# SSM intra-chunk decay matrices: masked prefix matmuls replaced by cumulative-sum rows staged in DRAM, broadcast back by DMA and exponentiated with a per-partition bias

A Trainium2 kernel in Tile, reviewed for correctness before it was run.

## The reference

~~~python
import math
import jax, jax.numpy as jnp
from jax import lax
import numpy as np
D_MODEL = 1024
BATCH = 1
SEQ = 512
DEPTH = 2
CHUNK = 64
N_A_LAYERS = DEPTH // 2
N_B_LAYERS = DEPTH - N_A_LAYERS
SSM_EXPAND = 2
D_INNER = SSM_EXPAND * D_MODEL
SSM_HEAD_DIM = 64
SSM_HEADS = D_INNER // SSM_HEAD_DIM
SSM_GROUPS = 8
SSM_HEADS_PER_GROUP = SSM_HEADS // SSM_GROUPS
D_STATE = 128
D_CONV = 4
CONV_DIM = D_INNER + 2 * SSM_GROUPS * D_STATE
D_IN_PROJ = 2 * D_INNER + 2 * SSM_GROUPS * D_STATE + SSM_HEADS
DT_MIN = 1e-3
DT_MAX = 1e-1
SB_HEADS = 16
SB_HEAD_DIM = D_MODEL // SB_HEADS
SB_WIDTH = SB_HEADS * SB_HEAD_DIM
Q_BLOCK = 128
D_FF = 4 * D_MODEL
DEEPNORM_ALPHA = (2 * DEPTH) ** 0.25
DEEPNORM_BETA = (8 * DEPTH) ** -0.25
LN_EPS = 1e-5
RMS_EPS = 1e-5
kernel_name = "ssd_stickbreak_yoco_deepnorm_trunk"
def layer_norm(x, g, b):
    xf = x.astype(jnp.float32)
    mu = jnp.mean(xf, axis=-1, keepdims=True)
    var = jnp.mean(jnp.square(xf - mu), axis=-1, keepdims=True)
    return ((xf - mu) * lax.rsqrt(var + LN_EPS) * g.astype(jnp.float32) + b.astype(jnp.float32)).astype(x.dtype)
def causal_depthwise_conv(u, w, b):
    c = u.shape[-1]
    y = lax.conv_general_dilated(
        u, w[:, None, :], window_strides=(1,), padding=[(D_CONV - 1, 0)],
        dimension_numbers=("NWC", "WIO", "NWC"), feature_group_count=c)
    return y + b
def segsum(a):
    t = a.shape[-1]
    cs = jnp.cumsum(a, axis=-1)
    diff = cs[..., :, None] - cs[..., None, :]
    mask = jnp.tril(jnp.ones((t, t), dtype=bool))
    return jnp.where(mask, diff, -jnp.inf)
def ssd_chunked_scan(x, da, bm, cm):
    b, l, h, p = x.shape
    c = l // CHUNK
    g, r, n = SSM_GROUPS, SSM_HEADS_PER_GROUP, D_STATE
    xc = x.reshape(b, c, CHUNK, g, r, p)
    bc = bm.reshape(b, c, CHUNK, g, n)
    cc = cm.reshape(b, c, CHUNK, g, n)
    a = da.astype(jnp.float32).reshape(b, c, CHUNK, g, r).transpose(0, 1, 3, 4, 2)
    a_cs = jnp.cumsum(a, axis=-1)
    decay_mat = jnp.exp(segsum(a))
    cb = jnp.einsum("bclgn,bcsgn->bcgls", cc, bc)
    y_diag = jnp.einsum("bcgls,bcgrls,bcsgrp->bclgrp", cb, decay_mat, xc)
    decay_states = jnp.exp(a_cs[..., -1:] - a_cs)
    states = jnp.einsum("bclgn,bcgrl,bclgrp->bcgrpn", bc, decay_states, xc).astype(jnp.float32)
    block_decay = jnp.exp(a_cs[..., -1])
    def step(carry, inp):
        s_c, d_c = inp
        return carry * d_c[..., None, None] + s_c, carry
    init = jnp.zeros((b, g, r, p, n), jnp.float32)
    _, prev = lax.scan(step, init, (jnp.moveaxis(states, 1, 0), jnp.moveaxis(block_decay, 1, 0)))
    prev = jnp.moveaxis(prev, 0, 1)
    y_off = jnp.einsum("bclgn,bcgrpn,bcgrl->bclgrp", cc, prev, jnp.exp(a_cs))
    return (y_diag + y_off).reshape(b, l, h, p).astype(x.dtype)
def mamba2_mixer(u, w_in, conv_w, conv_b, dt_bias, a_log, d_skip, norm_w, w_out):
    b, l, _ = u.shape
    zxbcdt = u @ w_in
    z = zxbcdt[..., :D_INNER]
    xbc = zxbcdt[..., D_INNER:D_INNER + CONV_DIM]
    dt_raw = zxbcdt[..., D_INNER + CONV_DIM:]
    xbc = jax.nn.silu(causal_depthwise_conv(xbc, conv_w, conv_b))
    xs = xbc[..., :D_INNER]
    bm = xbc[..., D_INNER:D_INNER + SSM_GROUPS * D_STATE].reshape(b, l, SSM_GROUPS, D_STATE)
    cm = xbc[..., D_INNER + SSM_GROUPS * D_STATE:].reshape(b, l, SSM_GROUPS, D_STATE)
    dt = jax.nn.softplus((dt_raw + dt_bias).astype(jnp.float32))
    a = -jnp.exp(a_log.astype(jnp.float32))
    xh = xs.reshape(b, l, SSM_HEADS, SSM_HEAD_DIM)
    y = ssd_chunked_scan(xh * dt[..., None].astype(xh.dtype), dt * a, bm, cm)
    y = (y + xh * d_skip[:, None]).reshape(b, l, D_INNER)
    yg = (y * jax.nn.silu(z)).astype(jnp.float32).reshape(b, l, SSM_GROUPS, D_INNER // SSM_GROUPS)
    yg = yg * lax.rsqrt(jnp.mean(jnp.square(yg), axis=-1, keepdims=True) + RMS_EPS)
    y = (yg.reshape(b, l, D_INNER) * norm_w.astype(jnp.float32)).astype(u.dtype)
    return y @ w_out
def shared_kv(h, w_k, w_v):
    b, l, _ = h.shape
    k = (h @ w_k).reshape(b, l, SB_HEADS, SB_HEAD_DIM).transpose(0, 2, 1, 3)
    v = (h @ w_v).reshape(b, l, SB_HEADS, SB_HEAD_DIM).transpose(0, 2, 1, 3)
    return k, v
def stick_breaking_attention(u, w_q, k, v, w_o):
    b, l, _ = u.shape
    q = (u @ w_q).reshape(b, l, SB_HEADS, SB_HEAD_DIM).transpose(0, 2, 1, 3) * (SB_HEAD_DIM ** -0.5)
    nb = l // Q_BLOCK
    kb = jnp.moveaxis(k.reshape(b, SB_HEADS, nb, Q_BLOCK, SB_HEAD_DIM), 2, 0)
    vb = jnp.moveaxis(v.reshape(b, SB_HEADS, nb, Q_BLOCK, SB_HEAD_DIM), 2, 0)
    idx = jnp.arange(Q_BLOCK)
    diag_mask = idx[None, :] < idx[:, None]
    later = (idx[:, None] > idx[None, :]).astype(jnp.float32)
    outs = []
    for i in range(nb):
        qi = q[:, :, i * Q_BLOCK:(i + 1) * Q_BLOCK]
        def step(carry, inp, qi=qi):
            acc, o = carry
            kj, vj, is_diag = inp
            z = jnp.einsum("bhqd,bhkd->bhqk", qi, kj).astype(jnp.float32)
            valid = jnp.logical_or(jnp.logical_not(is_diag), diag_mask)
            lo = jnp.where(valid, jax.nn.log_sigmoid(-z), 0.0)
            after = jnp.einsum("bhqj,js->bhqs", lo, later) + acc[..., None]
            logw = jnp.where(valid, z + lo + after, -jnp.inf)
            o = o + jnp.einsum("bhqk,bhkd->bhqd", jnp.exp(logw).astype(vj.dtype), vj).astype(jnp.float32)
            acc = acc + jnp.sum(lo, axis=-1)
            return (acc, o), None
        init = (jnp.zeros((b, SB_HEADS, Q_BLOCK), jnp.float32),
                jnp.zeros((b, SB_HEADS, Q_BLOCK, SB_HEAD_DIM), jnp.float32))
        xs = (kb[:i + 1][::-1], vb[:i + 1][::-1], jnp.arange(i + 1) == 0)
        (_, o_i), _ = lax.scan(step, init, xs)
        outs.append(o_i.astype(u.dtype))
    o = jnp.concatenate(outs, axis=2)
    o = o.transpose(0, 2, 1, 3).reshape(b, l, SB_WIDTH)
    return o @ w_o
def squared_relu_mlp(h, w1, w2):
    return jnp.square(jax.nn.relu(h @ w1)) @ w2
def setup_inputs(seed: int = 0) -> dict:
    key = jax.random.key(seed)
    ks = jax.random.split(key, 20)
    f32 = jnp.float32
    def nrm(k, shape, scale):
        return jax.random.normal(k, shape, f32) * scale
    x = nrm(ks[0], (BATCH, SEQ, D_MODEL), 1.0)
    ssm_w_in = nrm(ks[1], (N_A_LAYERS, D_MODEL, D_IN_PROJ), D_MODEL ** -0.5)
    ssm_conv_w = jax.random.uniform(ks[2], (N_A_LAYERS, D_CONV, CONV_DIM), f32, -0.5, 0.5)
    ssm_conv_b = nrm(ks[3], (N_A_LAYERS, CONV_DIM), 0.02)
    dt = jnp.exp(jax.random.uniform(ks[4], (N_A_LAYERS, SSM_HEADS), f32)
                 * (math.log(DT_MAX) - math.log(DT_MIN)) + math.log(DT_MIN))
    dt = jnp.maximum(dt, 1e-4)
    ssm_dt_bias = dt + jnp.log(-jnp.expm1(-dt))
    ssm_a_log = jnp.log(jax.random.uniform(ks[5], (N_A_LAYERS, SSM_HEADS), f32, 1.0, 16.0))
    ssm_d = 1.0 + nrm(ks[6], (N_A_LAYERS, SSM_HEADS), 0.1)
    ssm_norm_w = 1.0 + nrm(ks[7], (N_A_LAYERS, D_INNER), 0.1)
    ssm_w_out = nrm(ks[8], (N_A_LAYERS, D_INNER, D_MODEL), D_INNER ** -0.5 * DEEPNORM_BETA)
    sb_w_k = nrm(ks[9], (D_MODEL, SB_WIDTH), D_MODEL ** -0.5)
    sb_w_v = nrm(ks[10], (D_MODEL, SB_WIDTH), D_MODEL ** -0.5 * DEEPNORM_BETA)
    sb_w_q = nrm(ks[11], (N_B_LAYERS, D_MODEL, SB_WIDTH), D_MODEL ** -0.5)
    sb_w_o = nrm(ks[12], (N_B_LAYERS, SB_WIDTH, D_MODEL), SB_WIDTH ** -0.5 * DEEPNORM_BETA)
    mlp_w1 = nrm(ks[13], (DEPTH, D_MODEL, D_FF), D_MODEL ** -0.5)
    mlp_w2 = nrm(ks[14], (DEPTH, D_FF, D_MODEL), D_FF ** -0.5 * DEEPNORM_BETA)
    ln_mix_g = 1.0 + nrm(ks[15], (DEPTH, D_MODEL), 0.05)
    ln_mix_b = nrm(ks[16], (DEPTH, D_MODEL), 0.02)
    ln_mlp_g = 1.0 + nrm(ks[17], (DEPTH, D_MODEL), 0.05)
    ln_mlp_b = nrm(ks[18], (DEPTH, D_MODEL), 0.02)
    return {"x": x, "ssm_w_in": ssm_w_in, "ssm_conv_w": ssm_conv_w, "ssm_conv_b": ssm_conv_b,
            "ssm_dt_bias": ssm_dt_bias, "ssm_a_log": ssm_a_log, "ssm_d": ssm_d,
            "ssm_norm_w": ssm_norm_w, "ssm_w_out": ssm_w_out, "sb_w_k": sb_w_k, "sb_w_v": sb_w_v,
            "sb_w_q": sb_w_q, "sb_w_o": sb_w_o, "mlp_w1": mlp_w1, "mlp_w2": mlp_w2,
            "ln_mix_g": ln_mix_g, "ln_mix_b": ln_mix_b, "ln_mlp_g": ln_mlp_g, "ln_mlp_b": ln_mlp_b}
def reference(x, ssm_w_in, ssm_conv_w, ssm_conv_b, ssm_dt_bias, ssm_a_log, ssm_d, ssm_norm_w,
              ssm_w_out, sb_w_k, sb_w_v, sb_w_q, sb_w_o, mlp_w1, mlp_w2,
              ln_mix_g, ln_mix_b, ln_mlp_g, ln_mlp_b):
    h = x
    k = v = None
    for layer in range(DEPTH):
        if layer < N_A_LAYERS:
            i = layer
            mix = mamba2_mixer(h, ssm_w_in[i], ssm_conv_w[i], ssm_conv_b[i], ssm_dt_bias[i],
                               ssm_a_log[i], ssm_d[i], ssm_norm_w[i], ssm_w_out[i])
        else:
            if layer == N_A_LAYERS:
                k, v = shared_kv(h, sb_w_k, sb_w_v)
            j = layer - N_A_LAYERS
            mix = stick_breaking_attention(h, sb_w_q[j], k, v, sb_w_o[j])
        h = layer_norm(DEEPNORM_ALPHA * h + mix, ln_mix_g[layer], ln_mix_b[layer])
        h = layer_norm(DEEPNORM_ALPHA * h + squared_relu_mlp(h, mlp_w1[layer], mlp_w2[layer]),
                       ln_mlp_g[layer], ln_mlp_b[layer])
    return h
_drawn_inputs = setup_inputs
def setup_inputs(seed=0):
    import zlib
    import numpy as np
    out = dict(_drawn_inputs(seed))
    spreads = {}
    factors = {'ssm_conv_b': 4.123}
    for name, (base, spread) in spreads.items():
        noise = np.random.default_rng([zlib.crc32(name.encode()), seed]).standard_normal(out[name].shape)
        drawn = base * np.exp(spread * noise) if base else spread * noise
        out[name] = __import__('jax').numpy.asarray(drawn.astype(out[name].dtype))
    for name, factor in factors.items():
        out[name] = (out[name] * factor).astype(out[name].dtype)
    return out
~~~

## The kernel before

This version passed the check below.

Parts that the change does not touch are left out, as marked.

~~~python
from contextlib import ExitStack
import numpy as np
import concourse.bacc as _bacc
import concourse.bass as bass
import concourse.tile as tile
from concourse import bass_utils, mybir
from concourse._compat import with_exitstack
from concourse.masks import make_identity
F32 = mybir.dt.float32
F32R = mybir.dt.float32r
AF = mybir.ActivationFunctionType
ALU = mybir.AluOpType
PSUM = bass.MemoryType.PSUM
P = 128
T = 512
D = 1024
KD = D // P
NT = T // P
DI = 2048
G = 8
H = 32
HP = 64
NS = 128
FF = 4096
AH = 16
ALPHA = (2 * 2) ** 0.25
LN_EPS = 1e-5
RMS_EPS = 1e-5
@with_exitstack
def trunk(ctx: ExitStack, tc: tile.TileContext, io):
    nc = tc.nc
    cp = ctx.enter_context(tc.tile_pool(name="cp", bufs=1))
    ap = ctx.enter_context(tc.tile_pool(name="ap", bufs=5))
    wp = ctx.enter_context(tc.tile_pool(name="wp", bufs=4))
    lp = ctx.enter_context(tc.tile_pool(name="lp", bufs=2))
    ps = ctx.enter_context(tc.tile_pool(name="ps", bufs=4, space=PSUM))
    def psum(tag, shape, name):
        return ps.tile(shape, F32, tag=tag, name=name, bufs=4)
    def act_tile(name, dt=F32, shape=(P, KD, T)):
        return ap.tile(list(shape), dt, tag="act", name=name, bufs=5)
    def act_pair(name):
        return act_tile(name + "h", F32R), act_tile(name + "l", F32R)
    def f(x):
        return x.bitcast(F32)
    nc.scalar.preload_act_table_set("natural_log_exp_and_others")
    mhalf = cp.tile([P, 1], F32, name="mhalf")
    cw = cp.tile([P, 32, 4], F32, name="cw")
    cb_ = cp.tile([P, 32], F32, name="cbias")
    hv = cp.tile([P, 3, H], F32, name="hv")
    nw = cp.tile([P, 16], F32, name="nw")
    ones_r = cp.tile([P, P], F32R, name="ones_r")
    one = f(ones_r)
    nc.vector.memset(one, 1.0)
    warm = psum("bg", [P, 4, P], "warm")
    for _ in range(14):
        nc.tensor.matmul(warm, ones_r, ones_r.unsqueeze(1).to_broadcast([P, 4, P]), start=True, stop=True)
    ident = cp.tile([P, P], F32, name="ident")
    make_identity(nc, ident)
    tri_le = cp.tile([P, P], F32R, name="tri_le")
    nc.gpsimd.affine_select(tri_le, one, pattern=[[1, P]], compare_op=ALU.is_ge, fill=0.0,
                            base=0, channel_multiplier=-1)
    tri_gt = cp.tile([P, P], F32R, name="tri_gt")
    nc.gpsimd.affine_select(tri_gt, one, pattern=[[-1, P]], compare_op=ALU.is_gt, fill=0.0,
                            base=0, channel_multiplier=1)
    none_r = cp.tile([P, P], F32R, name="none_r")
    nc.vector.tensor_scalar(none_r, one, -1.0, None, ALU.mult)
    ntri_ge = cp.tile([P, P], F32R, name="ntri_ge")
    nc.gpsimd.affine_select(ntri_ge, f(none_r), pattern=[[-1, P]], compare_op=ALU.is_ge, fill=0.0,
                            base=0, channel_multiplier=1)
    nc.gpsimd.memset(mhalf, -0.5)
    stream = []
    marks = []
    for g in range(G):
        if g == 0:
            stream += [io["w_bc"][0, 0], io["w_bc"][0, 1], io["w_x"][0], io["w_x"][1]]
        if g + 1 < G:
            stream += [io["w_bc"][g + 1, 0], io["w_bc"][g + 1, 1]]
        stream += [io["w_z"][g, 0], io["w_z"][g, 1]]
        if g + 1 < G:
            stream += [io["w_x"][2 * g + 2], io["w_x"][2 * g + 3]]
        if g % 4 == 3:
            stream += [io["w_so"][g // 4, n, i] for n in range(2) for i in range(4)]
    M_ORDER = (0, 4, 1, 5, 2, 6, 3, 7)
    def w1_tile(layer, i):
        return io["w1"][layer, 8 * (i // 8) + M_ORDER[i % 8]]
# ... lines 86 to 123 left out
    taken = [0]
    extra = [None, 0, 0, True, 0]
    alt = {}
    sums = {}
    depth = [2]
    def emit_w():
# ... lines 130 to 137 left out
        def fetch(src, tag=None):
            if tag is not None:
                raw = pool.tile([P, 1024], F32, tag=tag, name=f"{tag}{i}", bufs=2)
            elif pool is not None and i % (2 + rb) >= 2:
                raw = pool.tile([P, 1024], F32, tag="rawx", name=f"wr{i}", bufs=rb)
            else:
                raw = wp.tile([P, 1024], F32, tag="raw", name=f"wr{i}", bufs=2)
            nc.sync.dma_start(raw, src)
            return raw
        item = stream[i]
# ... lines 148 to 164 left out
        else:
            hi = px.tile([P, 1024], F32R, tag="hi" + sfx, name=f"wh{i}", bufs=b)
            lo = px.tile([P, 1024], F32R, tag="lo" + sfx, name=f"wl{i}", bufs=b)
        nc.scalar.copy(hi, raw)
        eng = nc.gpsimd if extra[3] and i % 4 == 1 else nc.vector
        eng.tensor_sub(lo, raw, f(hi))
        ready.append((hi, lo))
    def prefetch(n):
        while len(ready) < min(len(stream), taken[0] + n):
            emit_w()
    def load_w(src):
# ... lines 176 to 179 left out
        return ready[i]
    def mm3(out, a, b, start, stop, skip=False):
        nc.tensor.matmul(out, a[0], b[0], start=start, stop=False, skip_group_check=skip)
        nc.tensor.matmul(out, a[0], b[1], start=False, stop=False, skip_group_check=skip)
        return nc.tensor.matmul(out, a[1], b[0], start=False, stop=stop, skip_group_check=skip)
    def proj(out, w, r, c0=0, c1=T):
        for _ in proj_steps(out, w, r, c0, c1):
# ... lines 187 to 228 left out
    def tok_out(name, act, srcs, v, first, tags, groups=None, after=None):
        nk = srcs.shape[1]
        for n in range(2):
            pts = [psum(tags[n], [P, T], f"{name}_{n}{t}") for t in range(NT)]
            ws = [None] * nk
            def step(i, t):
# ... lines 235 to 244 left out
            for i in range(nk - tail):
                for t in range(NT):
                    step(i, t)
            for gi, grp in enumerate(groups if last else [(t,) for t in range(NT)]):
                for i in range(nk - tail, nk):
                    if pend is not None and i - nk + tail == 1:
# ... lines 251 to 272 left out
    class Norm:
        def __init__(self, v, idx, name, final=False):
            self.v, self.idx, self.name, self.final = v, idx, name, final
            self.sums = idx % 2 == 1
            self.rs = lp.tile([P, NT], F32, tag="rs", name=f"{name}_rs", bufs=2)
            if self.sums:
                x = lp.tile([P, NT, 14], F32, tag="sums", name=f"{name}_sums", bufs=1)
                self.sm, self.nm, self.sq = x[:, :, 0:2], x[:, :, 2:3], x[:, :, 4:6]
                self.junk = None
            else:
                self.st = lp.tile([P, NT, 2, 6], F32, tag="st", name=f"{name}_st", bufs=1)
                self.mv = lp.tile([P, NT, 2], F32, tag="mv", name=f"{name}_mv", bufs=1)
# ... lines 285 to 295 left out
        def __call__(self, grp):
# ... lines 297 to 313 left out
            def shift(t, c0, c1, w):
# ... lines 315 to 317 left out
                else:
                    nc.vector.scalar_tensor_tensor(vs, vs, self.mv[:, t, 0:1], w, ALU.subtract, ALU.mult)
            def scale(t, c0, c1, b):
                vs = v[:, t, c0:c1]
                self.end = nc.vector.scalar_tensor_tensor(vs, vs, self.rs[:, t:t + 1], b, ALU.mult, ALU.add)
# ... lines 323 to 336 left out
        def turn(self, grp):
# ... lines 338 to 345 left out
            for mm in range(KD // 2):
                pt = psum("bg", [P, 2, w], f"{nm}_b{mm}{t0}")
                for j in range(2):
                    m = 2 * mm + j
                    for t in grp:
                        nc.tensor.transpose(pt[:, j, (t - t0) * P:(t - t0 + 1) * P], v[:, t, m * P:(m + 1) * P], ident)
                ms = slice(2 * mm, 2 * mm + 2)
                cs = slice(t0 * P, t1 * P)
                nc.scalar.copy(hh[:, ms, cs], pt)
                nc.vector.tensor_sub(hl[:, ms, cs], pt, f(hh[:, ms, cs]))
    PAIRS = [(0, 1), (2, 3)]
    M0 = 4
    def mlp_first(layer, ln, ws):
        ws = ws + [load_w(w1_tile(layer, m)) for m in range(len(ws), M0)]
        pts = [psum("mm", [P, T], f"f1_{layer}0{m}") for m in range(M0)]
        for c in range(2):
            for m in range(M0):
                proj(pts[m], ws[m], ln.hl, c * 256, c * 256 + 256)
        return pts
    def mlp(layer, ln, nxt, pts):
        v, h_ = ln.v, ln.hl
        W = P * 2
        rows = {1: (2, 3), 2: (0, 1)}
        cols = {1: slice(W, 2 * W), 2: slice(0, W)}
        started = set()
        with tc.tile_pool(name=f"mlp{layer}", bufs=1, reuse_waits="tile") as mp:
            extra[:] = [mp, 2, 0, False, marks[1 + 2 * layer]]
            depth[0] = 4
            def add(row, n, pts, stats=False, js=(0, 1)):
                for j in js:
                    t = rows[row][j]
                    vs = v[:, t, n * T:(n + 1) * T]
                    if (t, n) not in started:
                        started.add((t, n))
                        nc.vector.scalar_tensor_tensor(vs, vs, ALPHA, pts[j], ALU.mult, ALU.add)
                    elif stats:
                        nc.vector.scalar_tensor_tensor(vs, vs, 1.0, pts[j], ALU.mult, ALU.add,
                                                       accum_out=nxt.sm[:, t, n:n + 1])
                    else:
                        nc.vector.tensor_add(vs, pts[j], vs)
            for q in range(4):
                last = q == 3
                R = act_tile(f"r{layer}{q}")
                L = act_tile(f"l{layer}{q}", F32R).rearrange("p (a k) (b t) -> p a (k b) t", a=4, b=2)
                def part(nm):
                    return mp.tile([P, 4, W], F32R, tag=nm, name=f"{nm}{layer}{q}")
                A = {nm: (part("h" + nm), L[:, i] if i < 4 else part("l" + nm))
                     for i, nm in enumerate(("P1", "P5", "P6", "P7", "P2", "P3", "P4"))}
                def evac(m, pt):
                    r = R[:, m, :]
                    nc.scalar.activation(r, pt, AF.Relu)
                    nc.scalar.activation(r, r, AF.Square)
                def prepare(c):
                    ks, k2 = slice(2 * c, 2 * c + 2), slice(4 + 2 * c, 6 + 2 * c)
                    a11, a21, a12, a22 = R[:, ks, cols[1]], R[:, ks, cols[2]], R[:, k2, cols[1]], R[:, k2, cols[2]]
                    s1, s2 = (mp.tile([P, 2, W], F32, tag=nm, name=f"{nm}{layer}{q}{c}") for nm in ("u1", "u2"))
                    def split(nm, src):
                        h, l = (x[:, ks, :] for x in A[nm])
                        nc.scalar.copy(h, src)
                        nc.vector.tensor_sub(l, src, f(h))
                    split("P1", a11)
# ... lines 407 to 416 left out
                for i in range(8):
                    if q == 0 and i < M0:
                        pt = pts[i]
                    else:
                        w = load_w(w1_tile(layer, 8 * q + i))
                        pt = psum("mm", [P, T], f"f1_{layer}{q}{i}")
                        proj(pt, w, h_)
                    evac(M_ORDER[i], pt)
# ... lines 425 to 427 left out
                def bank(tag, nm):
                    return [psum(tag, [P, T], f"{nm}{layer}{q}{j}") for j in range(2)]
                def product(nm, pts, start=True, js=(0, 1), mid=None, ws=None):
                    ah, al = A[nm]
                    ws = {} if ws is None else ws
                    for s in range(2):
# ... lines 434 to 437 left out
                        for kk in range(2):
                            k, c = 2 * s + kk, slice(kk * T, (kk + 1) * T)
                            for j in js:
                                x = slice(j * P, (j + 1) * P)
                                end = mm3(pts[j], (ah[:, k, x], al[:, k, x]), (ws[s][0][:, c], ws[s][1][:, c]),
                                          start and k == 0, k == 3, skip=True)
                    return ws, end
                def by_token(nm, pts, then):
                    ws, end = product(nm, pts, False, (0,))
                    then(0)
                    with tc.issue_after(end.ins):
                        product(nm, pts, False, (1,), None, ws)
                    then(1)
                X = bank("bg", "X")
                product("P1", X)
                add(1, 0, X)
                Y = bank("bg", "Y")
                product("P5", Y)
                add(2, 1, Y)
                product("P6", X, False)
                add(1, 1, X)
                if last:
# ... lines 460 to 463 left out
                Z = bank("mm", "Z")
                product("P4", Z)
                add(2, 0, Z)
                if last:
                    def row2(j):
                        add(2, 0, X, True, (j,))
                        add(2, 1, X, True, (j,))
                        if nxt.final:
                            nxt((rows[2][j],))
                    def row1(j):
                        add(1, 1, Y, True, (j,))
                        nxt((rows[1][j],))
                    by_token("P7", X, row2)
                else:
                    product("P7", X, False)
                    add(2, 0, X)
                    add(2, 1, X)
                Z = bank("mm", "V")
                if last and not nxt.final:
                    nxt(rows[2])
                    with tc.issue_after(nxt.end.ins):
                        product("P2", Z)
                        add(1, 0, Z, True)
                        product("P3", Y, False, mid=lambda: nxt.turn(rows[2]))
                        add(1, 1, Y, True)
                        nxt(rows[1])
                        nxt.turn(rows[1])
                    continue
                product("P2", Z)
# ... lines 493 to 495 left out
                else:
                    product("P3", Y, False)
                    add(1, 1, Y)
        extra[:] = [None, 0, 0, False, 0]
        depth[0] = 2
    def ssm(sp, nxt_ln):
        x_h, x_l = act_pair("x_")
        def load_dt():
            raw = wp.tile([P, 1024], F32, tag="raw", name="wdt", bufs=2)[:, :KD * H]
            nc.sync.dma_start(raw, io["w_dt"])
            raw = raw.rearrange("p (k h) -> p k h", k=KD)
            w = [wp.tile([P, 1024], F32R, tag=t, name=f"wdt{t}", bufs=4) for t in ("hi", "lo")]
            wv = [x.rearrange("p (k h) -> p k h", k=KD) for x in w]
            for x in w:
                nc.gpsimd.memset(f(x), 0.0)
            nc.scalar.copy(wv[0][:, :, :H], raw)
            nc.vector.tensor_sub(wv[1][:, :, :H], raw, f(wv[0][:, :, :H]))
            return w
        xf = act_tile("xf")
        for i, (k0, k1) in enumerate(((0, 1), (1, 2), (2, 4), (4, 6), (6, 8))):
            nc.sync.dma_start(xf[:, k0:k1, :], io["xT"][:, k0:k1, :])
            if i == 0:
                wdt = load_dt()
# ... lines 519 to 521 left out
            for k in range(k0, k1):
                nc.scalar.copy(x_h[:, k, :], xf[:, k, :])
                nc.vector.tensor_sub(x_l[:, k, :], xf[:, k, :], f(x_h[:, k, :]))
        nc.scalar.dma_start(hv, io["hvec"].partition_broadcast(P))
        nc.scalar.dma_start(cw, io["conv_w"])
        nc.scalar.dma_start(cb_, io["conv_b"])
        nc.scalar.dma_start(nw, io["norm_w"])
        x_ = (x_h, x_l)
        CH = [P, NT, H]
        B4 = [P, 2, 4, HP]
        S4 = [P, 4, P]
        def pair(name, shape, tag, bufs):
            return tuple(sp.tile(shape, F32R, tag=tag + s, name=name + s, bufs=bufs) for s in "hl")
        def small(name, dt=F32):
            return sp.tile(CH, dt, name=name)
        def tmp(name):
            return sp.tile([P, T], F32, tag="xt", name=name, bufs=2).rearrange("p (a c h) -> p a c h", a=4, c=NT)
        dt = small("dt")
        da_h = small("da_h", F32R)
        da_l = small("da_l", F32R)
        E = small("E")
        bdec = small("bdec")
        dec_s = small("dec_s")
        def time_steps():
            w = wdt
            pd = psum("mm", [P, T], "pdt")
            proj(pd, w, x_)
            dT = sp.tile([P, T], F32, tag="cacc", name="dT", bufs=3)
            nc.scalar.copy(dT, pd)
            pdt = psum("bg", [P, NT, P], "pdtt")
            for t in range(NT):
                nc.tensor.transpose(pdt[:, t, :], dT[:, t * P:(t + 1) * P], ident)
            t1, t2 = tmp("dtt1"), tmp("dtt2")
            u, e, den, q = t1[:, 0], t1[:, 1], t1[:, 2], t1[:, 3]
            nc.vector.tensor_tensor(u, pdt[:, :, :H], hv[:, 0, :].unsqueeze(1).to_broadcast(CH), op=ALU.add)
            nc.scalar.activation(e, u, AF.Abs)
            nc.scalar.activation(e, e, AF.Exp, scale=-1.0)
            nc.vector.tensor_scalar(den, e, 2.0, None, ALU.add)
            nc.vector.reciprocal(den, den)
            nc.vector.tensor_mul(e, e, den)
            nc.vector.tensor_mul(q, e, e)
            nc.vector.tensor_scalar(den, q, 1.0 / 15.0, None, ALU.mult)
            for n in range(6, 0, -1):
                nc.vector.scalar_tensor_tensor(den, den, 1.0 / (2 * n + 1), q, ALU.add, ALU.mult)
            nc.vector.scalar_tensor_tensor(e, den, 1.0, e, ALU.add, ALU.mult)
            nc.vector.tensor_scalar(u, u, 0.0, None, ALU.max)
            nc.vector.scalar_tensor_tensor(dt, e, 2.0, u, ALU.mult, ALU.add)
            ea = t2[:, 0, 0, :]
            nc.scalar.activation(ea, hv[:, 1, :], AF.Exp)
            da = t2[:, 1]
            nc.vector.scalar_tensor_tensor(da, dt, -1.0, ea.unsqueeze(1).to_broadcast(CH), ALU.mult, ALU.mult)
            nc.vector.tensor_copy(da_h, da)
            nc.vector.tensor_sub(da_l, da, f(da_h))
            pa = psum("bg", CH, "pacs")
            pt_ = psum("bg", CH, "ptot")
            for o, l in ((pa, tri_le), (pt_, ones_r)):
                nc.tensor.matmul(o, l, da_h, start=True, stop=False)
                nc.tensor.matmul(o, l, da_l, start=False, stop=True)
            nc.scalar.activation(E, pa, AF.Exp)
            nc.scalar.activation(bdec, pt_, AF.Exp)
            dd = t2[:, 2]
            nc.scalar.copy(dd, pa)
            nc.vector.tensor_tensor(dd, pt_, dd, op=ALU.subtract)
            nc.scalar.activation(dec_s, dd, AF.Exp)
        batch = {"silu": [], "exp": []}
        def table_order(kind, ins):
            for other in batch["exp" if kind == "silu" else "silu"]:
                tc.add_manual_dep(ins.ins, other.ins.name,
                                  mybir.DependencyInfo(mybir.DependencyClass.NoSync, mybir.DependencyReason.DATA),
                                  reason="activation table order")
            batch[kind].append(ins)
        def conv(pt, ch, name):
            acc = sp.tile([P, T], F32, tag="cacc", name=f"ca_{name}", bufs=3)
            nc.scalar.activation(acc, pt, AF.Identity, bias=cb_[:, ch:ch + 1], scale=cw[:, ch, 3:4])
            for s in range(1, 4):
                nc.vector.scalar_tensor_tensor(acc[:, s:], pt[:, :T - s], cw[:, ch, 3 - s:4 - s], acc[:, s:],
                                               ALU.mult, ALU.add)
            table_order("silu", nc.scalar.activation(acc, acc, AF.Silu))
            return acc
        def v4(t):
# ... lines 602 to 607 left out
        def in_bc(q, j):
            g, nm = q.g, "BC"[j]
            w = load_w(io["w_bc"][g, j])
            pt = psum("mm", [P, T], f"p{nm}{g}")
            yield from proj_steps(pt, w, x_)
            acc = conv(pt, 16 + 8 * j + g, f"{nm}{g}")
            hl = pair(f"{nm}{g}", [P, T], nm, 1 + j)
            nc.vector.tensor_copy(hl[0], acc)
            nc.vector.tensor_sub(hl[1], acc, f(hl[0]))
# ... lines 617 to 619 left out
            q.B = hl
            pt = psum("bg", [P, NT, P], f"pbt{g}")
            for c in range(NT - 1):
                nc.tensor.transpose(pt[:, c, :], acc[:, c * P:(c + 1) * P], ident)
            q.bt = pair(f"bt{g}", [P, NT - 1, P], "bt", 1)
            nc.scalar.copy(q.bt[0], pt[:, :NT - 1, :])
            nc.vector.tensor_sub(q.bt[1], pt[:, :NT - 1, :], f(q.bt[0]))
        def in_x(q, j):
# ... lines 628 to 630 left out
            w = load_w(io["w_x"][2 * g + j])
            pt = psum("mm", [P, T], f"px{g}{j}")
            yield from proj_steps(pt, w, x_)
            q.xs.append(conv(pt, 2 * g + j, f"x{g}{j}"))
        def in_xt(q):
            g = q.g
            q.xd = sp.tile([P, NT, 4, 2, HP], F32R, tag="xd", name=f"xd{g}", bufs=1)
            q.xe = pair(f"xe{g}", [P, NT - 1, 256], "xe", 1)
            q.dx = sp.tile([P, NT, 256], F32, tag="dx", name=f"dx{g}", bufs=1)
            hs = slice(4 * g, 4 * g + 4)
            for cc in range(2):
                pt = psum("bg", [P, 2, 256], f"pxt{g}{cc}")
                for i in range(2):
                    c = 2 * cc + i
                    for j in range(2):
                        nc.tensor.transpose(pt[:, i, j * P:(j + 1) * P], q.xs[j][:, c * P:(c + 1) * P], ident)
                cs = slice(2 * cc, 2 * cc + 2)
                nc.vector.tensor_tensor(v4(q.dx[:, cs, :]), v4(pt),
                                        hv[:, 2, hs].unsqueeze(1).unsqueeze(3).to_broadcast(B4), op=ALU.mult)
                xt = sp.tile([P, T], F32, tag="xt", name=f"xt{g}{cc}", bufs=2).rearrange("p (c d) -> p c d", c=2)
                nc.vector.tensor_tensor(v4(xt), v4(pt), dt[:, cs, hs].unsqueeze(3).to_broadcast(B4), op=ALU.mult)
                nc.scalar.copy(q.xd[:, cs, :, 0, :], v4(xt))
                nc.vector.tensor_sub(q.xd[:, cs, :, 1, :], v4(xt), f(q.xd[:, cs, :, 0, :]))
                n = 2 - cc
                cs = slice(2 * cc, 2 * cc + n)
                nc.vector.tensor_tensor(v4(xt[:, :n]), v4(xt[:, :n]),
                                        dec_s[:, cs, hs].unsqueeze(3).to_broadcast([P, n, 4, HP]), op=ALU.mult)
                nc.scalar.copy(q.xe[0][:, cs, :], xt[:, :n])
                nc.vector.tensor_sub(q.xe[1][:, cs, :], xt[:, :n], f(q.xe[0][:, cs, :]))
        def in_z(q):
            g = q.g
            q.sz = []
            pts = [psum("mm", [P, 2, 256], f"pz{g}{tp}") for tp in range(2)]
            for j in range(2):
                w = load_w(io["w_z"][g, j])
                for tp in range(2):
                    for i in range(2):
                        ts_ = slice((2 * tp + i) * P, (2 * tp + i + 1) * P)
                        for k in range(4):
                            kk = 4 * j + k
                            c = slice(k * 256, (k + 1) * 256)
                            mm3(pts[tp][:, i, :], (x_h[:, kk, ts_], x_l[:, kk, ts_]), (w[0][:, c], w[1][:, c]),
                                i == 0 and kk == 0, kk == KD - 1, skip=True)
                            yield 0.5
            for tp in range(2):
                sz = sp.tile([P, 2, 256], F32, tag="sz", name=f"sz{g}{tp}", bufs=2)
                table_order("silu", nc.scalar.activation(sz, pts[tp], AF.Silu))
                q.sz.append(sz)
        def decays(q, cs=range(NT)):
            g = q.g
            hs = slice(4 * g, 4 * g + 4)
            if cs[0] == 0:
                q.dec = []
            for c in cs:
                nm = f"{g}_{c}"
                dm = pair(f"dm{nm}", S4, "dm", 1)
                for o, i in zip(dm, (da_h, da_l)):
                    nc.gpsimd.affine_select(o, f(i[:, c, hs]).unsqueeze(2).to_broadcast(S4), pattern=[[0, 4], [1, P]],
                                            compare_op=ALU.is_ge, fill=0.0, base=0, channel_multiplier=-1)
                pseg = psum("bg", S4, f"sg{nm}")
                nc.tensor.matmul(pseg, tri_gt, dm[0], start=True, stop=False)
                nc.tensor.matmul(pseg, tri_gt, dm[1], start=False, stop=True)
                dec = sp.tile(S4, F32, tag="dec", name=f"dec{nm}", bufs=4)
                table_order("exp", nc.scalar.activation(dec, pseg, AF.Exp))
                q.dec.append(dec)
        def scores(q):
            g = q.g
            pcb = psum("bg", [P, NT, P], f"cb{g}")
            for c in range(NT):
                cs = slice(c * P, (c + 1) * P)
                mm3(pcb[:, c, :], (q.B[0][:, cs], q.B[1][:, cs]), (q.C[0][:, cs], q.C[1][:, cs]), True, True)
            q.cbm = sp.tile([P, NT, P], F32, tag="cbm", name=f"cbm{g}", bufs=1)
            nc.scalar.copy(q.cbm, pcb)
            nc.gpsimd.affine_select(q.cbm, q.cbm, pattern=[[0, NT], [1, P]], compare_op=ALU.is_ge, fill=0.0,
                                    base=0, channel_multiplier=-1)
            q.pr = [None] * NT
            q.W = [None] * NT
        def front(q, c):
            g = q.g
            hs = slice(4 * g, 4 * g + 4)
            nm = f"{g}_{c}"
            dec = q.dec[c]
            eng = nc.gpsimd if c == 3 else nc.vector
            eng.tensor_tensor(dec, dec, q.cbm[:, c, :].unsqueeze(1).to_broadcast(S4), op=ALU.mult)
            W = q.W[c] = pair(f"W{nm}", S4, "W", 2)
            nc.scalar.copy(W[0], dec)
            nc.vector.tensor_sub(W[1], dec, f(W[0]))
            if c < NT - 1:
                pst = psum("bg", [P, 256], f"st{nm}")
                mm3(pst, (q.bt[0][:, c, :], q.bt[1][:, c, :]), (q.xe[0][:, c, :], q.xe[1][:, c, :]), True, True)
                if c == 0:
                    q.prev = sp.tile([P, 256], F32, tag="prev", name=f"pv{nm}", bufs=1)
                    nc.vector.tensor_copy(q.prev, pst)
                else:
                    nc.gpsimd.tensor_tensor(v3(q.prev), v3(q.prev),
                                            bdec[:, c, hs].unsqueeze(2).to_broadcast([P, 4, HP]), op=ALU.mult)
                    nc.vector.tensor_add(q.prev, pst, q.prev)
                nprev = q.prev
                pr = q.pr[c + 1] = pair(f"pr{nm}", [P, 256], "pr", 2)
                nc.scalar.copy(pr[0], nprev)
                nc.vector.tensor_sub(pr[1], nprev, f(pr[0]))
        def back(q, c):
            g = q.g
            hs = slice(4 * g, 4 * g + 4)
            cs = slice(c * P, (c + 1) * P)
            nm = f"{g}_{c}"
            if c == 0:
                q.yg = sp.tile([P, NT, 256], F32, tag="yg", name=f"yg{g}", bufs=1)
                q.ss = sp.tile([P, NT], F32, tag="ss", name=f"ss{g}", bufs=2)
            W, pr = q.W[c], q.pr[c]
            yc = q.yg[:, c, :]
            if c > 0:
                po = psum("bg", [P, 256], f"po{nm}")
                mm3(po, (q.C[0][:, cs], q.C[1][:, cs]), pr, True, True)
                nc.vector.tensor_tensor(v3(yc), v3(po), E[:, c, hs].unsqueeze(2).to_broadcast([P, 4, HP]), op=ALU.mult)
                nc.gpsimd.tensor_add(yc, yc, q.dx[:, c, :])
            py = psum("bg", [P, 4, 2, HP], f"py{nm}")
            for h in range(4):
                xh = q.xd[:, c, h, :, :].rearrange("p s d -> p (s d)")
                ph = py[:, h, :, :].rearrange("p s d -> p (s d)")
                nc.tensor.matmul(ph, W[0][:, h, :], xh, start=True, stop=False)
                nc.tensor.matmul(py[:, h, 0, :], W[1][:, h, :], q.xd[:, c, h, 0, :], start=False, stop=True)
            yl = sp.tile([P, 256], F32, tag="yl", name=f"yl{nm}", bufs=1)
            nc.scalar.copy(v3(yl), py[:, :, 1, :])
            nc.gpsimd.tensor_add(yc, yl, yc if c > 0 else q.dx[:, c, :])
            nc.vector.tensor_tensor(v3(yc), py[:, :, 0, :], v3(yc), op=ALU.add)
        def gate(q, c):
# ... lines 758 to 761 left out
        def finish(q, parts=1):
            g, yg = q.g, q.yg
            n = NT // parts
            for i in range(parts):
                cs = range(i * n, i * n + n)
                ss = q.ss[:, i * n:i * n + n]
                nc.gpsimd.tensor_scalar(ss, ss, 1.0 / 256.0, RMS_EPS, ALU.mult, ALU.add)
                nc.gpsimd.tensor_tensor(ss, ss, mhalf.to_broadcast([P, n]), op=ALU.pow)
                for c in cs:
                    nc.vector.tensor_scalar(yg[:, c, :], yg[:, c, :], q.ss[:, c:c + 1], None, ALU.mult)
                for j in range(2):
                    kt = 2 * g + j
                    pt = psum("bg", [P, n * P], f"pyt{g}{j}{i}")
                    for ci, c in enumerate(cs):
                        nc.tensor.transpose(pt[:, ci * P:(ci + 1) * P], yg[:, c, j * P:(j + 1) * P], ident)
                    ts_ = slice(i * n * P, (i + 1) * n * P)
                    oh, ol = yT[0][:, kt % 8, ts_], yT[1][:, kt % 8, ts_]
                    nc.scalar.activation(oh, pt, AF.Copy, scale=nw[:, kt:kt + 1])
                    nc.vector.scalar_tensor_tensor(ol, pt, nw[:, kt:kt + 1], f(oh), ALU.mult, ALU.subtract)
        fill = Filler()
        def run(gen):
# ... lines 783 to 793 left out
        for g in range(G):
# ... lines 795 to 830 left out
            if g == G - 1:
                def in_xd(i):
                    x = sp.tile([P, 2, 1024], F32R, tag="xd", name=f"wx{i}", bufs=1)
                    return x[:, 0, :], x[:, 1, :]
                def in_yd(i):
                    return tuple(sp.tile([P, 1024], F32R, tag=t, name=f"w{t}{i}", bufs=1) for t in ("dx", "yg"))
                alt[marks[0] - 4] = in_xd
                alt[marks[0] - 3] = in_yd
            if g % 4 == 3:
                half = g // 4
                if half == 0:
                    v = act_tile("v", F32, (P, NT, D))
                    nc.sync.dma_start(v, io["x"].rearrange("(t p) d -> p t d", p=P))
                    nxt_ln.v = v
                else:
                    nxt_ln.load_rows(lambda j, c0: sp.tile(S4, F32, tag="dec", name=f"lnr{j}{c0}", bufs=4)
                                     .rearrange("p a c -> p (a c)"), T)
                yt = yT
                tok_out(f"so{half}", lambda k, t: tuple(y[:, k, t * P:(t + 1) * P] for y in yt),
                        io["w_so"][half], v, half == 0, ("mm", "mm"),
                        PAIRS if half else None, nxt_ln if half else None)
            cur = nxt
    def attention(ln, nxt):
# ... lines 854 to 857 left out
        with tc.tile_pool(name="att", bufs=2, reuse_waits="tile") as at:
# ... lines 859 to 862 left out
            def pair(name, shape, tag, bufs):
                return tuple(at.tile(shape, F32R, tag=tag + s, name=name + s, bufs=bufs) for s in "hl")
            def v_alloc(pp):
                vp[pp] = at.tile([P, NT, 2, 4, 64], F32R, tag="vp", name=f"vp{pp}", bufs=2)
                return [load_w(io["w_v"][pp, j]) for j in range(2)]
            def vp_w(i):
                x = at.tile([P, 2, 1024], F32R, tag="vp", name=f"wvp{i}", bufs=2)
                return x[:, 0, :], x[:, 1, :]
            def qk_w(i):
                return tuple(at.tile([P, 1024], F32R, tag=n + "2", name=f"w{n}{i}", bufs=2) for n in "qk")
            def v_half(pp, wv, tp):
                pt = psum("mm", [P, 2, 256], f"pv{pp}{tp}")
                for i in range(2):
                    t = 2 * tp + i
                    yield from proj_tok_steps(pt[:, i, :], wv, h_, t, 256)
                for i in range(2):
                    t = 2 * tp + i
                    src = pt[:, i, :].rearrange("p (a b d) -> p a b d", a=2, b=2)
                    a = vp[pp][:, t, :, 0::3, :]
                    nc.scalar.copy(a, src)
                    nc.vector.tensor_sub(vp[pp][:, t, :, 1:3, :], src, f(a))
            def qk_evac(m, j, pt):
                nm = "qk"[j]
                a, b = slice(0, 64), slice(64, 128)
                x = at.tile([P, 2, T], F32R, tag=nm + "2", name=f"{nm}{m}", bufs=2)
                sc = 0.125 if j == 0 else 1.0
                lo = qlz[m % 2] if j == 0 else None
                for hd, (r, o) in enumerate(((a, b), (b, a))):
                    nc.scalar.activation(x[r, hd, :], pt[r, :], AF.Copy, scale=sc)
                    if j == 0:
                        nc.vector.scalar_tensor_tensor(lo[r, hd, :], pt[r, :], sc, f(x[r, hd, :]), ALU.mult,
                                                       ALU.subtract)
                        nc.scalar.activation(x[o, hd, :], pt[r, :], AF.Copy, scale=sc)
                    else:
                        nc.vector.tensor_sub(x[o, hd, :], pt[r, :], f(x[r, hd, :]))
                qk[m, j] = (x, lo)
            def qk_proj(m, j):
                w = load_w(io["w_qk"][m, j])
                pt = psum("mm", [P, T], f"p{'qk'[j]}{m}")
                yield from proj_steps(pt, w, h_)
                qk_evac(m, j, pt)
# ... lines 904 to 957 left out
            def z_stage(u):
# ... lines 959 to 975 left out
                e4 = at.tile([P, T], F32, tag="u", name=f"u{nm}", bufs=2)
# ... lines 977 to 988 left out
            def w_stage(u):
# ... lines 990 to 1011 left out
                w = at.tile([P, T], F32, tag="wf", name=f"wf{nm}", bufs=2)[:, :n]
# ... lines 1013 to 1018 left out
            def pv_stage(u):
# ... lines 1020 to 1030 left out
                if b == 2:
                    r, c = slice(64 * hd, 64 * hd + 64), slice(64 - 64 * hd, 128 - 64 * hd)
                    if hd == 0:
                        st[m] = at.tile([P, T], F32, tag="os", name=f"os{m}", bufs=2)
# ... lines 1035 to 1042 left out
            ident_r = at.tile([P, P], F32R, name="ident_r", bufs=1)
            nc.gpsimd.tensor_copy(ident_r, ident)
            hide = at.tile([P, P], F32R, name="hide", bufs=1)
# ... lines 1046 to 1048 left out
            qlz = [at.tile([P, 2, T], F32R, name=f"qlz{i}", bufs=1) for i in range(2)]
# ... lines 1050 to 1094 left out
            nxt.load_rows(lambda j, c0: at.tile([P, T], F32, tag=("u", "wf")[j], name=f"lnr{j}{c0}", bufs=2), T)
# ... lines 1096 to 1102 left out
    with tc.tile_pool(name="ssd", bufs=1, reuse_waits="tile") as sp:
# ... lines 1104 to 1145 left out
def kernel(**inputs):
# ... lines 1147 to 1149 left out
    for n, v in arrs.items():
        io[n] = nc.dram_tensor(n, v.shape, mybir.dt.from_np(v.dtype), kind="ExternalInput").ap()
    io["out"] = nc.dram_tensor("out", (T, D), F32, kind="ExternalOutput").ap()
# ... lines 1153 to 1158 left out
~~~

## The change

The SSD decay matrix exp(cs[t] − cs[s]) was built for each group and chunk from two masked GPSIMD copies and two matmuls. This version computes all cumulative sums once as rows, parks them in a small DRAM tile, and broadcasts the four heads' rows to all 128 partitions by DMA. Causality is applied by filling the upper part with −1e30, and −cs[s] enters as the bias of the Exp. The causal mask on the C·B scores, the `tri_gt` constant and the `dm` buffers are then no longer needed, which takes work off TensorE, GPSIMD and the "bg" banks.

~~~diff
--- before.py
+++ after.py
@@ -33,8 +33,9 @@
     ap = ctx.enter_context(tc.tile_pool(name="ap", bufs=5))
     wp = ctx.enter_context(tc.tile_pool(name="wp", bufs=4))
     lp = ctx.enter_context(tc.tile_pool(name="lp", bufs=2))
     ps = ctx.enter_context(tc.tile_pool(name="ps", bufs=4, space=PSUM))
+    dp = ctx.enter_context(tc.tile_pool(name="dp", bufs=1, space=bass.MemoryType.DRAM))
     def psum(tag, shape, name):
         return ps.tile(shape, F32, tag=tag, name=name, bufs=4)
     def act_tile(name, dt=F32, shape=(P, KD, T)):
         return ap.tile(list(shape), dt, tag="act", name=name, bufs=5)
@@ -58,11 +59,8 @@
     make_identity(nc, ident)
     tri_le = cp.tile([P, P], F32R, name="tri_le")
     nc.gpsimd.affine_select(tri_le, one, pattern=[[1, P]], compare_op=ALU.is_ge, fill=0.0,
                             base=0, channel_multiplier=-1)
-    tri_gt = cp.tile([P, P], F32R, name="tri_gt")
-    nc.gpsimd.affine_select(tri_gt, one, pattern=[[-1, P]], compare_op=ALU.is_gt, fill=0.0,
-                            base=0, channel_multiplier=1)
     none_r = cp.tile([P, P], F32R, name="none_r")
     nc.vector.tensor_scalar(none_r, one, -1.0, None, ALU.mult)
     ntri_ge = cp.tile([P, P], F32R, name="ntri_ge")
     nc.gpsimd.affine_select(ntri_ge, f(none_r), pattern=[[-1, P]], compare_op=ALU.is_ge, fill=0.0,
@@ -541,8 +539,10 @@
         da_l = small("da_l", F32R)
         E = small("E")
         bdec = small("bdec")
         dec_s = small("dec_s")
+        ncs = small("ncs")
+        cs_rows = dp.tile([NT, H, P], F32, name="cs_rows")
         def time_steps():
             w = wdt
             pd = psum("mm", [P, T], "pdt")
             proj(pd, w, x_)
@@ -576,8 +576,15 @@
             pt_ = psum("bg", CH, "ptot")
             for o, l in ((pa, tri_le), (pt_, ones_r)):
                 nc.tensor.matmul(o, l, da_h, start=True, stop=False)
                 nc.tensor.matmul(o, l, da_l, start=False, stop=True)
+            pr = psum("mm", [P, P], "pcsr")
+            for i, x in enumerate((da_h, da_l)):
+                nc.tensor.matmul(pr, x.rearrange("p c h -> p (c h)"), tri_le, start=i == 0, stop=i == 1)
+            rows = sp.tile([P, P], F32, name="csr")
+            nc.scalar.copy(rows, pr)
+            nc.sync.dma_start(cs_rows.rearrange("c h t -> (c h) t"), rows)
+            nc.scalar.activation(ncs, pa, AF.Copy, scale=-1.0)
             nc.scalar.activation(E, pa, AF.Exp)
             nc.scalar.activation(bdec, pt_, AF.Exp)
             dd = t2[:, 2]
             nc.scalar.copy(dd, pa)
@@ -681,18 +688,17 @@
             hs = slice(4 * g, 4 * g + 4)
             if cs[0] == 0:
                 q.dec = []
             for c in cs:
-                nm = f"{g}_{c}"
-                dm = pair(f"dm{nm}", S4, "dm", 1)
-                for o, i in zip(dm, (da_h, da_l)):
-                    nc.gpsimd.affine_select(o, f(i[:, c, hs]).unsqueeze(2).to_broadcast(S4), pattern=[[0, 4], [1, P]],
-                                            compare_op=ALU.is_ge, fill=0.0, base=0, channel_multiplier=-1)
-                pseg = psum("bg", S4, f"sg{nm}")
-                nc.tensor.matmul(pseg, tri_gt, dm[0], start=True, stop=False)
-                nc.tensor.matmul(pseg, tri_gt, dm[1], start=False, stop=True)
-                dec = sp.tile(S4, F32, tag="dec", name=f"dec{nm}", bufs=4)
-                table_order("exp", nc.scalar.activation(dec, pseg, AF.Exp))
+                dec = sp.tile(S4, F32, tag="dec", name=f"dec{g}_{c}", bufs=4)
+                nc.sync.dma_start(dec.rearrange("p h t -> p (h t)"),
+                                  cs_rows[c, hs, :].rearrange("h t -> (h t)").partition_broadcast(P))
+                nc.gpsimd.affine_select(dec, dec, pattern=[[0, 4], [1, P]], compare_op=ALU.is_ge, fill=-1e30,
+                                        base=0, channel_multiplier=-1)
+                for h in range(4):
+                    i = 4 * g + h
+                    table_order("exp", nc.scalar.activation(dec[:, h, :], dec[:, h, :], AF.Exp,
+                                                            bias=ncs[:, c, i:i + 1]))
                 q.dec.append(dec)
         def scores(q):
             g = q.g
             pcb = psum("bg", [P, NT, P], f"cb{g}")
@@ -700,19 +706,16 @@
                 cs = slice(c * P, (c + 1) * P)
                 mm3(pcb[:, c, :], (q.B[0][:, cs], q.B[1][:, cs]), (q.C[0][:, cs], q.C[1][:, cs]), True, True)
             q.cbm = sp.tile([P, NT, P], F32, tag="cbm", name=f"cbm{g}", bufs=1)
             nc.scalar.copy(q.cbm, pcb)
-            nc.gpsimd.affine_select(q.cbm, q.cbm, pattern=[[0, NT], [1, P]], compare_op=ALU.is_ge, fill=0.0,
-                                    base=0, channel_multiplier=-1)
             q.pr = [None] * NT
             q.W = [None] * NT
         def front(q, c):
             g = q.g
             hs = slice(4 * g, 4 * g + 4)
             nm = f"{g}_{c}"
             dec = q.dec[c]
-            eng = nc.gpsimd if c == 3 else nc.vector
-            eng.tensor_tensor(dec, dec, q.cbm[:, c, :].unsqueeze(1).to_broadcast(S4), op=ALU.mult)
+            nc.vector.tensor_tensor(dec, dec, q.cbm[:, c, :].unsqueeze(1).to_broadcast(S4), op=ALU.mult)
             W = q.W[c] = pair(f"W{nm}", S4, "W", 2)
             nc.scalar.copy(W[0], dec)
             nc.vector.tensor_sub(W[1], dec, f(W[0]))
             if c < NT - 1:
~~~

## The check

The check is the build for the chip, then a run in the instruction-level simulator with its race detector on. The run must end, and the outputs must be finite and agree with the reference within bounds. The ways it can end:

A. it passes
B. a data race: two accesses to the same memory (SBUF, PSUM or DRAM) that nothing orders, a PSUM bank conflict among them
C. a semaphore race: a wait that different increments can meet, or an increment or clear that is not ordered with a wait and can change what the wait sees
D. deadlock or hang: instructions wait on each other for ever, whether the build finds the cycle, the simulator stops, or the run times out
E. NaN or inf turns up in an output or on the way
F. wrong values: finite, but they differ from the reference by more than the check allows
G. a read of memory that was never written or still holds another tile's data, or an access out of bounds
H. the build refuses the kernel: no space, an operand or instruction that the hardware rules do not allow, or a check of the builder such as low-precision accumulation
I. the chip stops the program with an error

## The review, before the run

**DRAM round trip (most at stake).** `nc.sync.dma_start(cs_rows.rearrange("c h t -> (c h) t"), rows)` writes the tile, and every `decays` call reads it back on the same SP queue. The Trainium skill's page on DMA bandwidth and descriptors says that queue order does not order a read after a write, so a completion wait is required. `cs_rows` comes from a tile pool in DRAM space, so its accesses enter the dependency history and the reader gets that wait. It is written once and has one buffer, so there is no WAR or reuse hazard. `decays` formerly read `da_h` and `da_l`, which `time_steps` produces, so every call already follows `time_steps` in code order.

**Layout.** `pr` is da.T @ tri_le. Its partition is c·32+h, and its column t sums j ≤ t, because `tri_le[j,t]` keeps t−j ≥ 0. Viewed as (c h) t this is `cs_rows[c,h,t]`, and all 128×128 elements are written. The read `cs_rows[c, hs, :]` is 4×128 contiguous floats. After the broadcast it is [128, 512], matching `dec.rearrange("p h t -> p (h t)")`. The bias column is `ncs[:, c, 4g+h]` = −pa[s,c,h], which gives cs[t] − cs[s]. The old matmul summed s < j ≤ t, the same quantity.

**Mask.** The select keeps t − s ≥ 0 and fills −1e30 before the Exp, so the positive differences above the diagonal never reach it. Exp(−1e30 − cs) is 0. `q.cbm` is now unmasked but finite, so the product is 0 there. The visible reader of `cbm` is `front`, which always multiplies by the masked `dec`.

**`dec` slots.** There are four, as before. The first write moves from an ACT instruction to an SP DMA. Chain per tile: DMA, in-place GPSIMD select (the old `cbm` select was also in place), four Exps on disjoint columns, DVE multiply, then the `W` split. All are tracked accesses of one tile. The release point is unchanged. `load_rows` already uses tag "dec" in group 7.

**PSUM.** `pcsr` adds one "mm" tile after `pdt`. `pdt` is released by the `dT` copy, which does not depend on `pcsr`, so `pcsr` can always obtain a slot. Its start/stop pair is a normal two-matmul group in its own bank. "bg" loses the `sg` tiles.

**Table order.** Four Exps per chunk now enter `batch["exp"]`. The added edges still point to earlier instructions in code order, so they form no cycle.

**Space.** `csr` and `ncs` add 512 B each per partition. The `dm` pair frees 4 KiB and `tri_gt` frees 512 B.

**Operands.** Both matmul operands are F32R tiles written as F32R. `AF.Copy` with a scale and a [P,1] bias are forms the kernel already uses. No GPSIMD instruction touches PSUM. The broadcast repeats only the source, which is legal.

**Numerics.** This is the real change: a direct segment sum becomes a difference of two prefix sums. With dt about 0.15 in the largest heads and a up to 16, |cs| reaches about 300 over 128 steps. One fp32 ulp there is 3e-5, so the worst heads get a relative error of a few 1e-5 in `dec`; ordinary heads get a few 1e-6. The reference also subtracts cumsums, though over 64 steps. The passing version already computes `dec_s` as exp(pt − pa) with the same cancellation. On the diagonal, row and column sums may round differently, leaving exp(~1e-5) instead of 1, which is harmless.

**Least trust.** The DRAM tile's write-to-read ordering, then the lost precision. A use of `tri_gt` in the omitted attention lines would be a name error at build. The suffix sum attention needs is inclusive, which `ntri_ge` provides, so that use is unlikely.

Chances: A 0.80, B 0.04, C 0.01, D 0.04, E 0.01, F 0.04, G 0.01, H 0.05, I 0.00.

Forecast: A

## The result

The version passed the check.

## An earlier try

An earlier version of this change produced NaN or inf:

~~~text
NonfiniteError: dt.float32@dec1_2_931_set+256:[[512, 128], [1, 128]]_acted has 23 nonfinite elements, 0.140380859375%
~~~

From that version to this one:

~~~diff
--- before.py
+++ after.py
@@ -54,21 +54,18 @@
     nc.vector.memset(one, 1.0)
     warm = psum("bg", [P, 4, P], "warm")
     for _ in range(14):
         nc.tensor.matmul(warm, ones_r, ones_r.unsqueeze(1).to_broadcast([P, 4, P]), start=True, stop=True)
     ident = cp.tile([P, P], F32, name="ident")
     make_identity(nc, ident)
     tri_le = cp.tile([P, P], F32R, name="tri_le")
     nc.gpsimd.affine_select(tri_le, one, pattern=[[1, P]], compare_op=ALU.is_ge, fill=0.0,
                             base=0, channel_multiplier=-1)
-    tri_gt = cp.tile([P, P], F32R, name="tri_gt")
-    nc.gpsimd.affine_select(tri_gt, one, pattern=[[-1, P]], compare_op=ALU.is_gt, fill=0.0,
-                            base=0, channel_multiplier=1)
     none_r = cp.tile([P, P], F32R, name="none_r")
     nc.vector.tensor_scalar(none_r, one, -1.0, None, ALU.mult)
     ntri_ge = cp.tile([P, P], F32R, name="ntri_ge")
     nc.gpsimd.affine_select(ntri_ge, f(none_r), pattern=[[-1, P]], compare_op=ALU.is_ge, fill=0.0,
                             base=0, channel_multiplier=1)
     nc.gpsimd.memset(mhalf, -0.5)
     stream = []
     marks = []
     for g in range(G):
@@ -689,40 +686,41 @@
         def decays(q, cs=range(NT)):
             g = q.g
             hs = slice(4 * g, 4 * g + 4)
             if cs[0] == 0:
                 q.dec = []
             for c in cs:
                 dec = sp.tile(S4, F32, tag="dec", name=f"dec{g}_{c}", bufs=4)
                 nc.sync.dma_start(dec.rearrange("p h t -> p (h t)"),
                                   cs_rows[c, hs, :].rearrange("h t -> (h t)").partition_broadcast(P))
+                nc.gpsimd.affine_select(dec, dec, pattern=[[0, 4], [1, P]], compare_op=ALU.is_ge, fill=-1e30,
+                                        base=0, channel_multiplier=-1)
                 for h in range(4):
                     i = 4 * g + h
                     table_order("exp", nc.scalar.activation(dec[:, h, :], dec[:, h, :], AF.Exp,
                                                             bias=ncs[:, c, i:i + 1]))
                 q.dec.append(dec)
         def scores(q):
             g = q.g
             pcb = psum("bg", [P, NT, P], f"cb{g}")
             for c in range(NT):
                 cs = slice(c * P, (c + 1) * P)
                 mm3(pcb[:, c, :], (q.B[0][:, cs], q.B[1][:, cs]), (q.C[0][:, cs], q.C[1][:, cs]), True, True)
             q.cbm = sp.tile([P, NT, P], F32, tag="cbm", name=f"cbm{g}", bufs=1)
-            nc.vector.tensor_tensor(q.cbm, pcb, f(tri_le).unsqueeze(1).to_broadcast([P, NT, P]), op=ALU.mult)
+            nc.scalar.copy(q.cbm, pcb)
             q.pr = [None] * NT
             q.W = [None] * NT
         def front(q, c):
             g = q.g
             hs = slice(4 * g, 4 * g + 4)
             nm = f"{g}_{c}"
             dec = q.dec[c]
-            nc.vector.scalar_tensor_tensor(dec, dec, 1.0, q.cbm[:, c, :].unsqueeze(1).to_broadcast(S4),
-                                           ALU.min, ALU.mult)
+            nc.vector.tensor_tensor(dec, dec, q.cbm[:, c, :].unsqueeze(1).to_broadcast(S4), op=ALU.mult)
             W = q.W[c] = pair(f"W{nm}", S4, "W", 2)
             nc.scalar.copy(W[0], dec)
             nc.vector.tensor_sub(W[1], dec, f(W[0]))
             if c < NT - 1:
                 pst = psum("bg", [P, 256], f"st{nm}")
                 mm3(pst, (q.bt[0][:, c, :], q.bt[1][:, c, :]), (q.xe[0][:, c, :], q.xe[1][:, c, :]), True, True)
                 if c == 0:
                     q.prev = sp.tile([P, 256], F32, tag="prev", name=f"pv{nm}", bufs=1)
                     nc.vector.tensor_copy(q.prev, pst)
~~~

## Which parts matter

Each of these was run through the same check:

- the change without its part at lines 580 to 580 (from `nc.scalar.activation(E, pa, AF.Exp)`) of the kernel before: was refused by the build ("  line 1149, in kernel: with tile.TileContext(nc, schedule_with_timeline_sim=True) as tc:")

## Why

**Mask before Exp.** This place decided the outcome. `dec` holds cs[t] broadcast along partitions s, and each Exp adds `bias=ncs[:, c, i:i + 1]`, which is −cs[s]. For t ≥ s the argument is at most zero up to rounding. For t < s, cs[t] − cs[s] is positive: it is minus the sum of `da` over the steps after t up to s. The passing version overwrites that half first, with `compare_op=ALU.is_ge, fill=-1e30`. The Exp then sees about −1e30 there, whose exponential is 0 in fp32.

The earlier try had the same rows, DMA and bias, but no select in `decays`. It stopped with "dec1_2_931_set+256:[[512, 128], [1, 128]]_acted has 23 nonfinite elements". By the naming `dec{g}_{c}`, this is group 1, chunk 2. Offset 256 in a row of 512 is h = 2, so head 6. The share fits too, since 23 of 128×128 is 0.1404%. fp32 exp overflows above about 88.7, so a few (s, t) pairs at the far corner had a decay sum larger than that.

That version repaired the values afterwards: `ALU.min` with 1.0 clamped `dec`, and `q.cbm` was multiplied by `tri_le`. By arithmetic, min(inf, 1) times 0 is 0, so the product would have been right. The inf had already been stored by the Exp, and the check refuses that. Several edits separate the two versions, but only the added select can change what that Exp reads.

**Dropping the mask on `cbm`.** In the kernel before, the segment sum for t < s was an empty sum, so Exp gave 1. The select on `q.cbm` was then what removed those entries. It may go now because `dec` itself is 0 there and the unmasked `cbm` is finite. A fill of 0.0, as in the removed select, would leave exp(−cs[s]) for t < s with nothing behind it to remove it (not run).

**DRAM round trip.** `nc.sync.dma_start(cs_rows.rearrange("c h t -> (c h) t"), rows)` comes before the loads in code order (the call of `time_steps` is in lines left out, but `decays` already read its `da_h` before the change), and every `dec` load reads the same pool tile. The race detector found nothing, so the generated waits order write and reads in the simulator. With the inserted block before `nc.scalar.activation(E, pa, AF.Exp)` left out, `cs_rows` and `ncs` have no writer, and the build refused the kernel. The line shown is only the `TileContext` statement, so its reason is inferred.

**Layout.** `x.rearrange("p c h -> p (c h)")` as the stationary operand puts (c, h) on partitions, which matches `cs_rows` of [NT, H, P]. The bias index `4 * g + h` and the slice `hs` name the same heads. A shifted head in either would pair one head's rows with another's sums (not run).

**Precision.** A difference of two prefix sums replaces a direct segment sum. The result stayed within bounds. The size of the error, and how near it came to the bound, is not shown.

## On a chip

The simulator's Exp returned a usable value at about −1e30; the Trainium skill's page "ScalarE activation tables: per-element evaluation and per-set limits" says such finite out-of-range inputs go through a saturation cubic, whose coefficients are not shown, so a chip run should confirm the zero. The agreement of the decay values on the chip is likewise not shown, and neither is any change in running time.

## The review in hindsight

The forecast was right. The deciding step was the Mask paragraph: "fills −1e30 before the Exp, so the positive differences above the diagonal never reach it", followed by the point that an unmasked but finite `cbm` times 0 is 0. The earlier try confirms that this ordering is what keeps the numbers finite.

One comparison is missing. "Least trust" named the DRAM ordering and lost precision, while the place where an earlier version really broke was the exponent's range. The review had the number at hand: its estimate "|cs| reaches about 300" lies far above fp32 exp's limit near 88.7. It used that figure only for rounding and never set it against overflow. That comparison would have shown that the positive arguments must be removed before the Exp, so that the select is not merely a relocated causal mask. The 300 is a rough estimate for the heads with the largest dt and a; the tool text shows the limit passed for one head in one chunk and says nothing of the others.

The worry about `tri_gt` in lines not shown is closed by the pass.

## What to carry to other kernels

When a decay matrix is formed as exp of a difference of cumulative sums, estimate the largest positive difference in the half that will be discarded and compare it with exp's overflow limit. Mask the argument before the Exp: a zero multiply alone turns an inf into NaN, and a clamp before it may mend the product, but the inf has already been written and a check on intermediates stops there. When a second mask is removed, confirm that the remaining factor is exactly zero there and the other factor finite.
